# A change to a kernel

A Trainium2 kernel in Tile. Each change is traced through the code before it is run; then its result is given, and at the end why.

## The inputs

From the reference program:

~~~python
D_MODEL = 1024
BATCH = 1
SEQ = 1024
DEPTH = 2
DEC_BATCH = 8
DEC_SEQ = 1
PAST_LEN = 8192
PAGE_SIZE = 128
N_EVEN = (DEPTH + 1) // 2
N_ODD = DEPTH // 2
EPS = 1e-6
A_WIDTH = D_MODEL
A_HEAD_DIM = 64
A_HEADS = A_WIDTH // A_HEAD_DIM
A_GROUPS = 2
A_STATE = 128
A_CONV = 4
A_CONV_DIM = A_WIDTH + 2 * A_GROUPS * A_STATE
SSD_CHUNK = 128
B_WIDTH = D_MODEL
B_CHUNK = 128
B_GROUPS = B_WIDTH // 128
C_WIDTH = D_MODEL
C_CONV = 31
D_WIDTH = D_MODEL
D_HEADS = 16
D_BLOCK = D_WIDTH // D_HEADS
D_CONV = 4
LRU_C = 8.0
EVEN_IN = 2 * A_WIDTH + 2 * A_GROUPS * A_STATE + A_HEADS + 3 * B_WIDTH
EVEN_MIX = A_WIDTH + B_WIDTH
EVEN_SPLITS = [A_WIDTH, A_WIDTH + A_CONV_DIM, A_WIDTH + A_CONV_DIM + A_HEADS,
               A_WIDTH + A_CONV_DIM + A_HEADS + B_WIDTH,
               A_WIDTH + A_CONV_DIM + A_HEADS + 2 * B_WIDTH]
ODD_IN = 3 * C_WIDTH + 2 * D_WIDTH
ODD_MIX = C_WIDTH + D_WIDTH
ODD_SPLITS = [C_WIDTH, 2 * C_WIDTH, 3 * C_WIDTH, 3 * C_WIDTH + D_WIDTH]
~~~

The reference program's inputs, by name, type and shape:

~~~text
x_prompt: float32 [1, 1024, 1024]
x_sample: float32 [8, 1, 1024]
state_ssm: float32 [1, 8, 16, 64, 128]
state_ssd_conv: float32 [1, 8, 3, 1536]
state_ccv: float32 [1, 8, 30, 1024]
state_lru_conv: float32 [1, 8, 3, 1024]
state_lru: float32 [1, 8, 1024]
norm_even: float32 [1, 1024]
w_in_even: float32 [1, 1024, 5648]
ssd_conv_w: float32 [1, 4, 1536]
ssd_conv_b: float32 [1, 1536]
ssd_dt_bias: float32 [1, 16]
ssd_a_log: float32 [1, 16]
ssd_d: float32 [1, 16]
ssd_norm: float32 [1, 1024]
gmlp_ln_g: float32 [1, 1024]
gmlp_ln_b: float32 [1, 1024]
gmlp_w_s: float32 [1, 8, 128, 128]
gmlp_b_s: float32 [1, 8, 128]
w_out_even: float32 [1, 2048, 1024]
norm_odd: float32 [1, 1024]
w_in_odd: float32 [1, 1024, 5120]
ccv_w: float32 [1, 31, 1024]
ccv_b: float32 [1, 1024]
ccv_ln_g: float32 [1, 1024]
ccv_ln_b: float32 [1, 1024]
lru_conv_w: float32 [1, 4, 1024]
lru_conv_b: float32 [1, 1024]
lru_wa: float32 [1, 16, 64, 64]
lru_ba: float32 [1, 1024]
lru_wx: float32 [1, 16, 64, 64]
lru_bx: float32 [1, 1024]
lru_lambda: float32 [1, 1024]
w_out_odd: float32 [1, 2048, 1024]
final_norm: float32 [1024]
~~~

## The kernel

This version passes the check below.

~~~python
from contextlib import ExitStack
import concourse.bass as bass
import concourse.tile as tile
from concourse import mybir
from concourse._compat import with_exitstack
from concourse.masks import make_identity
F32 = mybir.dt.float32
F32R = mybir.dt.float32r
AF = mybir.ActivationFunctionType
OP = mybir.AluOpType
P = 128
L = 1024
NS = 8
NT = L + NS
CH = NT // 3
NB = 8
NC = 8
EPS = 1e-6
NHEAP = 22
PROW = {}
_r = 0
for _n, _k in (("ssd_norm", 1), ("gmlp_ln_g", 1), ("gmlp_ln_b", 1), ("norm_odd", 1), ("ccv_w", 31), ("ccv_b", 1),
               ("ccv_ln_g", 1), ("ccv_ln_b", 1), ("lru_conv_w", 4), ("lru_conv_b", 1), ("lru_ba", 1), ("lru_bx", 1),
               ("lru_lambda", 1), ("ssd_d", 1), ("ssd_a_log", 1), ("ssd_conv_w", 4), ("ssd_conv_b", 1)):
    PROW[_n] = _r
    _r += _k
PR_ALL = _r
PROW["bc_w"] = _r
PROW["bc_b"] = _r + 4
PR_BC = _r + 5
S_SSD, S_LRUC, S_LRU, S_BC = 0, 24, 48, 56
SR_ALL, SR_BC = 56, 80
@with_exitstack
def tile_trunk(ctx, tc, a, o):
    nc = tc.nc
    V, S, T, G, SY = nc.vector, nc.scalar, nc.tensor, nc.gpsimd, nc.sync
    cp = ctx.enter_context(tc.tile_pool(name="cp", bufs=1))
    wp = ctx.enter_context(tc.tile_pool(name="wp", bufs=2))
    hp = ctx.enter_context(tc.tile_pool(name="hp", bufs=1))
    sp = ctx.enter_context(tc.tile_pool(name="sp", bufs=2))
    pm = ctx.enter_context(tc.tile_pool(name="pm", bufs=2, space=bass.MemoryType.PSUM))
    pside = ctx.enter_context(tc.tile_pool(name="pside", bufs=2, space=bass.MemoryType.PSUM))
    dp = ctx.enter_context(tc.tile_pool(name="dp", bufs=1, space=bass.MemoryType.DRAM))
    def heap(name, shape=None, dt=F32):
        return hp.tile(shape or [P, NT], dt, name=name, tag="heap", bufs=NHEAP)
    def ld(name, shape=None):
        return hp.tile(shape or [P, NT], F32, name=name, tag="ld", bufs=2)
    def mmp(name):
        return pm.tile([P, 3, 512], F32, name=name, tag="mm", bufs=2)
    def side(name):
        return pside.tile([P, 512], F32, name=name, tag="side", bufs=2)
    def dram(name, shape):
        return dp.tile(shape, F32, name=name, tag=name, bufs=1)
    def rowb(src, off, n, parts=P):
        return bass.AP(tensor=src.tensor, offset=src.offset + off, ap=[[0, parts], [1, n]])
    def v3(t):
        return t.rearrange("p (c n) -> p c n", c=3)
    ident = cp.tile([P, P], F32, name="ident")
    make_identity(nc, ident)
    tri = cp.tile([P, P], F32, name="tri")
    ones = cp.tile([P, P], F32, name="ones")
    V.memset(ones, 1.0)
    G.affine_select(out=tri, in_=ones, pattern=[[1, P]], compare_op=OP.is_ge, fill=0.0, base=0, channel_multiplier=-1)
    epsc = cp.tile([P, 1], F32, name="epsc")
    V.memset(epsc, EPS)
    hnh = cp.tile([P, NB, NT], F32R, name="hnh")
    hnl = cp.tile([P, NB, NT], F32R, name="hnl")
    xh_in = [hnh[:, k, :] for k in range(NB)]
    xl_in = [hnl[:, k, :] for k in range(NB)]
    def load_w(src, name):
        K, n = src.shape[0] // P, src.shape[1]
        raw = wp.tile([P, K, n], F32, name="wr_" + name, tag="wr")
        SY.dma_start(raw, src.rearrange("(k p) c -> p k c", p=P))
        wh = wp.tile([P, K, n], F32R, name="wh_" + name, tag="wh")
        S.copy(wh, raw)
        wl = wp.tile([P, K, n], F32R, name="wl_" + name, tag="wl")
        V.tensor_sub(wl, raw, wh.bitcast(F32))
        return wh, wl
    def unit(wh, wl, n0, xh, xl, name):
        ps = mmp("mm_" + name)
        K = len(xh)
        for c in range(3):
            for k in range(K):
                cs = slice(c * CH, (c + 1) * CH)
                w1, w2 = wh[:, k, n0:n0 + P], wl[:, k, n0:n0 + P]
                T.matmul(ps[:, c, :CH], w1, xh[k][:, cs], start=k == 0, stop=False)
                T.matmul(ps[:, c, :CH], w1, xl[k][:, cs], start=False, stop=False)
                T.matmul(ps[:, c, :CH], w2, xh[k][:, cs], start=False, stop=k == K - 1)
        return ps[:, :, :CH]
    def in_unit(w, col, name):
        wh, wl = load_w(w[:, col:col + P], name)
        return unit(wh, wl, 0, xh_in, xl_in, name)
    def split(src, name):
        h = heap("h_" + name, dt=F32R)
        S.copy(h, src)
        l = heap("l_" + name, dt=F32R)
        V.tensor_sub(l, src, h.bitcast(F32))
        return h, l
    def out_quarter(w, row0, mixes, res, name):
        outs = []
        for d in range(4):
            wh, wl = load_w(w[row0:row0 + 512, d * 256:(d + 1) * 256], f"{name}{d}")
            for e in range(2):
                j = 2 * d + e
                ps = unit(wh, wl, e * P, [m[0] for m in mixes], [m[1] for m in mixes], f"{name}{d}{e}")
                r = ld(f"r_{name}{j}")
                SY.dma_start(r, res[j])
                t = heap(f"ro_{name}{j}")
                V.tensor_add(v3(t), ps, v3(r))
                outs.append(t)
                yield j, t
    def run_quarter(w, row0, mixes, res, dst, name):
        for j, t in out_quarter(w, row0, mixes, res, name):
            SY.dma_start(dst[j], t)
    def rstd_bcast(s, n, name):
        ps = side("nst_" + name)
        for c in range(9):
            lo = c * P if c < 8 else NT - P
            T.matmul(ps[:, c:c + 1], s[:, lo:lo + P], ones[:, 0:1], start=True, stop=True)
        st = sp.tile([P, 9], F32, name="st_" + name, tag="nst")
        S.activation(st, ps[:, :9], AF.Sqrt, bias=epsc, scale=1.0 / n)
        V.reciprocal(st, st)
        R = heap("R_" + name)
        ps = mmp("nb_" + name)
        flat = ps.rearrange("p a b -> p (a b)")
        for c in range(9):
            lo, i0 = (c * P, 0) if c < 8 else (L, P - NS)
            T.matmul(flat[:, lo:lo + P - i0], st[:, c:c + 1].to_broadcast([P, P]), ident[:, i0:], start=True, stop=True)
        S.copy(R, flat[:, :NT])
        return R
    x_p, x_s = a["x_prompt"][0], a["x_sample"].rearrange("b t d -> (b t) d")
    w_in_e, w_out_e = a["w_in_even"][0], a["w_out_even"][0]
    w_in_o, w_out_o = a["w_in_odd"][0], a["w_out_odd"][0]
    gb = heap("gb", [P, L])
    S.dma_start(gb, rowb(a["norm_even"], 0, L))
    xts = []
    for c in range(9):
        n = P if c < 8 else NS
        xt = heap(f"xt{c}", [P, L])
        SY.dma_start(xt[:n], x_p[c * P:(c + 1) * P] if c < 8 else x_s)
        xts.append(xt)
    for c in range(9):
        n = P if c < 8 else NS
        xt = xts[c]
        xn = heap(f"xn{c}", [P, L])
        st = sp.tile([P, 1], F32, name=f"xst{c}", tag="xst")
        S.activation(xn[:n], xt[:n], AF.Square, accum_out=st[:n])
        S.activation(st[:n], st[:n], AF.Sqrt, bias=epsc[:n], scale=1.0 / L)
        V.reciprocal(st[:n], st[:n])
        V.scalar_tensor_tensor(xn[:n], xt[:n], st[:n], gb[:n], op0=OP.mult, op1=OP.mult)
        for q in range(2):
            ps = side(f"xnT{c}{q}")
            for i in range(4):
                j = q * 4 + i
                T.transpose(ps[:, i * P:i * P + n], xn[:n, j * P:(j + 1) * P], ident[:n, :n])
            src = ps.rearrange("p (i t) -> p i t", i=4)[:, :, :n]
            dh = hnh[:, q * 4:q * 4 + 4, c * P:c * P + n]
            S.copy(dh, src)
            V.tensor_sub(hnl[:, q * 4:q * 4 + 4, c * P:c * P + n], src, dh.bitcast(F32))
    ps_v = [None] * NB
    ZC, XC, DTC, UC, VC, GC = 0, 1024, 2560, 2576, 3600, 4624
    vg = []
    def v_unit(j):
        ps = in_unit(w_in_e, VC + j * P, f"v{j}")
        t = heap(f"vg{j}")
        S.activation(v3(t), ps, AF.Gelu_apprx_tanh)
        return t
    vg.append(v_unit(0))
    res0 = dram("res0", [NB, P, NT])
    for c in range(9):
        n = P if c < 8 else NS
        xo = heap(f"xo{c}", [P, NB, P])
        for q in range(2):
            ps = side(f"xT{c}{q}")
            for i in range(4):
                j = q * 4 + i
                T.transpose(ps[:, i * P:i * P + n], xts[c][:n, j * P:(j + 1) * P], ident[:n, :n])
            S.copy(xo[:, q * 4:q * 4 + 4, :n], ps.rearrange("p (i t) -> p i t", i=4)[:, :, :n])
        SY.dma_start(res0[:, :, c * P:c * P + n].rearrange("j p t -> p j t"), xo[:, :, :n])
    for j in range(1, 4):
        vg.append(v_unit(j))
    pr = heap("pr", [P, L])
    for name, r in PROW.items():
        if name in ("bc_w", "bc_b", "ssd_d", "ssd_a_log"):
            continue
        src = a[name]
        if name == "ssd_conv_w":
            S.dma_start(pr[r:r + 4], src[0, :, :L])
            S.dma_start(pr[PROW["bc_w"]:PROW["bc_w"] + 4, :512], src[0, :, L:])
        elif name == "ssd_conv_b":
            S.dma_start(pr[r:r + 1], src[:, :L])
            S.dma_start(pr[PROW["bc_b"]:PROW["bc_b"] + 1, :512], src[:, L:])
        elif len(src.shape) == 3:
            S.dma_start(pr[r:r + src.shape[1]], src[0])
        else:
            S.dma_start(pr[r:r + 1], src)
    hrow = sp.tile([2, 16], F32, name="hrow")
    S.dma_start(hrow[0:1], a["ssd_d"])
    S.dma_start(hrow[1:2], a["ssd_a_log"])
    hexp = heap("hexp", [2, 16, 64])
    V.tensor_copy(hexp, hrow[:, :, None].to_broadcast([2, 16, 64]))
    S.dma_start(pr[PROW["ssd_d"]:PROW["ssd_d"] + 2], hexp.rearrange("p h e -> p (h e)"))
    pc = cp.tile([P, NB, PR_BC], F32, name="pc")
    for q in range(2):
        R = PR_BC if q == 0 else PR_ALL
        ps = side(f"pct{q}")
        for i in range(4):
            j = q * 4 + i
            T.transpose(ps[:, i * P:i * P + R], pr[:R, j * P:(j + 1) * P], ident[:R, :R])
        V.tensor_copy(pc[:, q * 4:q * 4 + 4, :R], ps.rearrange("p (i t) -> p i t", i=4)[:, :, :R])
    def pcol(name, j, k=0):
        return pc[:, j, PROW[name] + k:PROW[name] + k + 1]
    sr = heap("sr", [P, L])
    ssc = a["state_ssd_conv"][0].rearrange("b k c -> (b k) c")
    S.dma_start(sr[S_SSD:S_SSD + 24], ssc[:, :L])
    S.dma_start(sr[S_LRUC:S_LRUC + 24], a["state_lru_conv"][0].rearrange("b k c -> (b k) c"))
    S.dma_start(sr[S_LRU:S_LRU + 8], a["state_lru"][0])
    S.dma_start(sr[S_BC:S_BC + 24, :512], ssc[:, L:])
    sc = cp.tile([P, NB, SR_BC], F32, name="sc")
    for q in range(2):
        R = SR_BC if q == 0 else SR_ALL
        ps = side(f"sct{q}")
        for i in range(4):
            j = q * 4 + i
            T.transpose(ps[:, i * P:i * P + R], sr[:R, j * P:(j + 1) * P], ident[:R, :R])
        V.tensor_copy(sc[:, q * 4:q * 4 + 4, :R], ps.rearrange("p (i t) -> p i t", i=4)[:, :, :R])
    for j in range(4, 8):
        vg.append(v_unit(j))
    wsr = ld("wsr", [P, NB, P])
    S.dma_start(wsr, a["gmlp_w_s"][0].rearrange("g t s -> t g s"))
    wsT = heap("wsT", [P, NB, P])
    for q in range(2):
        ps = side(f"wsT{q}")
        for i in range(4):
            T.transpose(ps[:, i * P:(i + 1) * P], wsr[:, q * 4 + i, :], ident)
        V.tensor_mul(wsT[:, q * 4:q * 4 + 4, :], ps.rearrange("p (i t) -> p i t", i=4),
                     tri[:, None, :].to_broadcast([P, 4, P]))
    bsb = ld("bsb", [P, NB, P])
    S.dma_start(bsb, rowb(a["gmlp_b_s"], 0, L).rearrange("p (g t) -> p g t", g=NB))
    biasT = heap("biasT", [P, NB, P])
    for q in range(2):
        ps = side(f"rs{q}")
        T.matmul(ps, ones, wsT[:, q * 4:q * 4 + 4, :].rearrange("p g t -> p (g t)"), start=True, stop=True)
        for i in range(4):
            g = q * 4 + i
            V.scalar_tensor_tensor(biasT[:, g, :], ps[:, i * P:(i + 1) * P], pcol("gmlp_ln_b", g), bsb[:, g, :],
                                   op0=OP.mult, op1=OP.add)
    w00 = cp.tile([P, NB], F32, name="w00")
    S.dma_start(w00, bass.AP(tensor=a["gmlp_w_s"].tensor, offset=a["gmlp_w_s"].offset, ap=[[0, P], [P * P, NB]]))
    gw = cp.tile([P, NB], F32, name="gw")
    V.tensor_mul(gw, w00, pc[:, :, PROW["gmlp_ln_g"]])
    vt = [heap(f"vt{c}", [P, L]) for c in range(8)]
    vs = heap("vs", [NS, L])
    for q in range(2):
        for c in range(9):
            n, lo = (P, c * P) if c < 8 else (NS, L)
            ps = side(f"vT{q}{c}")
            for i in range(4):
                T.transpose(ps[:n, i * P:(i + 1) * P], vg[q * 4 + i][:, lo:lo + n], ident)
            dst = (vt[c] if c < 8 else vs)[:, q * 512:(q + 1) * 512]
            if c % 2:
                S.copy(dst, ps[:n])
            else:
                V.tensor_copy(dst, ps[:n])
    for c in range(9):
        n = P if c < 8 else NS
        t = vt[c] if c < 8 else vs
        bst = sp.tile([P, 2, 6], F32, name=f"bst{c}", tag="bst")
        for q in range(2):
            V.bn_stats(bst[:n, q, :], t[:, q * 512:(q + 1) * 512])
        mv = sp.tile([P, 2], F32, name=f"mv{c}", tag="mv")
        V.bn_aggr(mv[:n], bst[:n])
        S.activation(mv[:n, 1:2], mv[:n, 1:2], AF.Sqrt, bias=epsc[:n])
        V.reciprocal(mv[:n, 1:2], mv[:n, 1:2])
        V.tensor_scalar(t, t, mv[:n, 0:1], mv[:n, 1:2], op0=OP.subtract, op1=OP.mult)
    lgb = ld("lgb", [NS, L])
    S.dma_start(lgb, rowb(a["gmlp_ln_g"], 0, L, NS))
    lbb = ld("lbb", [NS, L])
    S.dma_start(lbb, rowb(a["gmlp_ln_b"], 0, L, NS))
    V.tensor_mul(lgb, lgb, vs)
    V.tensor_add(lgb, lgb, lbb)
    SY.dma_start(o["gmlp_v_sample"].rearrange("a b t d -> (a b t) d"), lgb)
    def ug_block(g):
        pu = in_unit(w_in_e, UC + g * P, f"u{g}")
        u = heap(f"u{g}")
        S.activation(v3(u), pu, AF.Gelu_apprx_tanh)
        pg = in_unit(w_in_e, GC + g * P, f"g{g}")
        s = heap(f"sg{g}")
        S.activation(v3(s), pg, AF.Silu)
        V.tensor_mul(u, u, s)
        for q in range(2):
            ps = side(f"mx{g}{q}")
            for i in range(4):
                T.matmul(ps[:, i * P:(i + 1) * P], vt[q * 4 + i][:, g * P:(g + 1) * P], wsT[:, g, :], start=True, stop=True)
            V.scalar_tensor_tensor(s[:, q * 512:(q + 1) * 512].rearrange("p (i t) -> p i t", i=4),
                                   ps.rearrange("p (i t) -> p i t", i=4), pcol("gmlp_ln_g", g),
                                   biasT[:, g:g + 1, :].to_broadcast([P, 4, P]), op0=OP.mult, op1=OP.add)
        ps = side(f"mxs{g}")
        T.transpose(ps[:, :NS], vs[:, g * P:(g + 1) * P], ident[:NS, :NS])
        V.scalar_tensor_tensor(s[:, L:], ps[:, :NS], gw[:, g:g + 1], biasT[:, g, 0:1].to_broadcast([P, NS]),
                               op0=OP.mult, op1=OP.add)
        V.tensor_mul(u, u, s)
        return split(u, f"mb{g}")
    res1, res2, res3, res4 = (dram(f"res{i}", [NB, P, NT]) for i in (1, 2, 3, 4))
    mb = [ug_block(g) for g in range(4)]
    run_quarter(w_out_e, 1024, mb, res0, res1, "ob0")
    mb = [ug_block(g) for g in range(4, 8)]
    run_quarter(w_out_e, 1536, mb, res1, res2, "ob1")
    draw = heap("draw", [32, NT])
    raw = wp.tile([P, NB, 16], F32, name="wr_dt", tag="wr")
    SY.dma_start(raw, w_in_e[:, DTC:DTC + 16].rearrange("(k p) c -> p k c", p=P))
    whl = wp.tile([P, NB, 32], F32R, name="wh_dt", tag="wh")
    S.copy(whl[:, :, :16], raw)
    V.tensor_sub(whl[:, :, 16:], raw, whl[:, :, :16].bitcast(F32))
    ps = mmp("mm_dt")
    for c in range(3):
        for k in range(NB):
            cs = slice(c * CH, (c + 1) * CH)
            T.matmul(ps[:32, c, :CH], whl[:, k, :], xh_in[k][:, cs], start=k == 0, stop=False)
            T.matmul(ps[:16, c, :CH], whl[:, k, :16], xl_in[k][:, cs], start=False, stop=k == NB - 1)
    S.copy(v3(draw), ps[:32, :, :CH])
    sel = cp.tile([32, 16], F32, name="sel")
    V.tensor_add(sel, ident[:32, :16], ident[:32, 16:32])
    dtb = cp.tile([P, 16], F32, name="dtb")
    S.dma_start(dtb, rowb(a["ssd_dt_bias"], 0, 16))
    ea = cp.tile([P, 16], F32, name="ea")
    S.dma_start(ea, rowb(a["ssd_a_log"], 0, 16))
    S.activation(ea, ea, AF.Exp)
    def softplus(dst, t, n, name):
        tm = sp.tile([P, 4, n], F32, name="spt_" + name, tag="spt", bufs=1)
        e, s, s2, p = (tm[:, i, :] for i in range(4))
        V.scalar_tensor_tensor(e, t, -1.0, t, op0=OP.mult, op1=OP.max)
        S.activation(e, e, AF.Exp, scale=-1.0)
        V.tensor_scalar(s, e, 2.0, None, op0=OP.add)
        V.reciprocal(s, s)
        V.tensor_mul(s, s, e)
        V.tensor_mul(s2, s, s)
        V.tensor_scalar(p, s2, 1.0 / 15.0, None, op0=OP.mult)
        for q in (13.0, 11.0, 9.0, 7.0, 5.0, 3.0):
            V.scalar_tensor_tensor(p, p, 1.0 / q, s2, op0=OP.add, op1=OP.mult)
        V.scalar_tensor_tensor(p, p, 1.0, s, op0=OP.add, op1=OP.mult)
        V.tensor_scalar(e, t, 0.0, None, op0=OP.max)
        V.scalar_tensor_tensor(dst, p, 2.0, e, op0=OP.mult, op1=OP.add)
    dt = cp.tile([P, 144], F32, name="dt")
    ps = side("dtT")
    T.matmul(ps[:, 128:144], draw[:, :P], sel, start=True, stop=True)
    for c in range(9):
        n, lo = (P, c * P) if c < 8 else (NS, L)
        T.matmul(ps[:n, c * 16:(c + 1) * 16], draw[:, lo:lo + n], sel, start=True, stop=True)
    dtr = sp.tile([P, 144], F32, name="dtr", bufs=1)
    V.tensor_add(dtr.rearrange("p (c h) -> p c h", h=16), ps[:, :144].rearrange("p (c h) -> p c h", h=16),
                 dtb[:, None, :].to_broadcast([P, 9, 16]))
    softplus(dt, dtr, 144, "dt")
    dA = cp.tile([P, 128], F32, name="dA")
    V.scalar_tensor_tensor(dA.rearrange("p (c h) -> p c h", h=16), dt[:, :128].rearrange("p (c h) -> p c h", h=16), -1.0,
                           ea[:, None, :].to_broadcast([P, 8, 16]), op0=OP.mult, op1=OP.mult)
    csv = cp.tile([P, 128], F32, name="csv")
    dec = cp.tile([P, 128], F32, name="dec")
    dtot = cp.tile([P, 128], F32, name="dtot")
    ps = side("cs")
    T.matmul(ps[:, :128], tri, dA, start=True, stop=True)
    T.matmul(ps[:, 128:256], ones, dA, start=True, stop=True)
    V.tensor_copy(csv, ps[:, :128])
    V.tensor_sub(dec, ps[:, 128:256], csv)
    S.activation(dec, dec, AF.Exp)
    S.activation(dtot, ps[:, 128:256], AF.Exp)
    csT = heap("csT", [16, 8, P])
    for q in range(2):
        ps = side(f"csT{q}")
        for i in range(4):
            c = q * 4 + i
            T.matmul(ps[:16, i * P:(i + 1) * P], dA[:, c * 16:(c + 1) * 16], tri, start=True, stop=True)
        S.copy(csT[:, q * 4:q * 4 + 4, :], ps[:16].rearrange("p (i t) -> p i t", i=4))
    csd = dram("csd", [8, 16, P])
    SY.dma_start(csd.rearrange("c h l -> h c l"), csT)
    def conv4(rw, dst, w, bcol, srow, j, name):
        pw, pb = PROW[w], PROW[bcol]
        col = lambda k: pc[:, j, pw + k:pw + k + 1]
        S.activation(dst, rw, AF.Identity, bias=pc[:, j, pb:pb + 1], scale=col(3))
        for k in range(3):
            d = 3 - k
            V.scalar_tensor_tensor(dst[:, d:L], rw[:, :L - d], col(k), dst[:, d:L], op0=OP.mult, op1=OP.add)
        st = sc[:, j, srow:srow + 24].rearrange("p (b k) -> p k b", k=3)
        for k in range(3):
            V.scalar_tensor_tensor(dst[:, L:], st[:, k, :], col(k), dst[:, L:], op0=OP.mult, op1=OP.add)
    def tail_rows(t, lo, n, name, *outs):
        ps = side("tl_" + name)
        T.transpose(ps[:n, :P], t[:, lo:lo + n], ident)
        rows = sp.tile([38, P], F32, name="rows_" + name, tag="rows", bufs=3)
        S.copy(rows[:n], ps[:n, :P])
        i = 0
        for dst in outs:
            m = dst.shape[0]
            SY.dma_start(dst, rows[i:i + m])
            i += m
    def x_unit(col, j, bc, dst, name):
        ps = in_unit(w_in_e, XC + col, name)
        rw = heap(f"rw_{name}")
        S.copy(v3(rw), ps)
        conv4(rw, dst, "bc_w" if bc else "ssd_conv_w", "bc_b" if bc else "ssd_conv_b", S_BC if bc else S_SSD, j, name)
        S.activation(dst, dst, AF.Silu)
        tail_rows(rw, L - 3, 11, name, o["ssd_conv_prompt"][0, 0, :, col:col + P], o["ssd_conv_sample"][0, :, 2, col:col + P])
    SY.dma_start(o["ssd_conv_sample"][0, :, 0:2, :], a["state_ssd_conv"][0, :, 1:3, :])
    Bm, Cm, xy = [None, None], [None, None], [None] * 8
    bcs = dram("bcs", [4, NS, P])
    def bc_unit(g):
        Bm[g] = heap(f"B{g}")
        x_unit(1024 + g * P, g, True, Bm[g], f"B{g}")
        Cm[g] = heap(f"C{g}")
        x_unit(1280 + g * P, 2 + g, True, Cm[g], f"C{g}")
        ps = side(f"bcs{g}")
        T.transpose(ps[:NS, :P], Bm[g][:, L:], ident)
        T.transpose(ps[:NS, P:2 * P], Cm[g][:, L:], ident)
        t = sp.tile([NS, 2, P], F32, name=f"bcr{g}", tag="bcr", bufs=1)
        V.tensor_copy(t, ps[:NS, :2 * P].rearrange("p (i t) -> p i t", i=2))
        SY.dma_start(bcs[2 * g:2 * g + 2].rearrange("i b n -> b i n"), t)
    def ssd_group(g):
        h0 = g * 8
        st = heap(f"S{g}", [P, 2, 512])
        for c in range(NC):
            cs = slice(c * P, (c + 1) * P)
            tg = f"{g}_{c}"
            hs = c * 16 + h0
            cb_b = ld("csb" + tg, [P, 8, P])
            SY.dma_start(cb_b, rowb(csd, (c * 16 + h0) * P, 8 * P).rearrange("p (h l) -> p h l", h=8))
            px = side("px" + tg)
            for i in range(4):
                T.transpose(px[:, i * P:(i + 1) * P], xy[g * 4 + i][:, cs], ident)
            xx = heap("xx" + tg, [P, 2, 8, 64])
            V.tensor_mul(xx[:, 0], px.rearrange("p (h e) -> p h e", h=8), dt[:, hs:hs + 8, None].to_broadcast([P, 8, 64]))
            V.tensor_mul(xx[:, 1], xx[:, 0], dec[:, hs:hs + 8, None].to_broadcast([P, 8, 64]))
            pb = side("pb" + tg)
            T.transpose(pb[:, :P], Bm[g][:, cs], ident)
            T.matmul(pb[:, P:2 * P], Bm[g][:, cs], Cm[g][:, cs], start=True, stop=True)
            bt = sp.tile([P, P], F32, name="bt" + tg, tag="bt")
            S.copy(bt, pb[:, :P])
            cbm = sp.tile([P, P], F32, name="cbm" + tg, tag="cbm")
            V.tensor_mul(cbm, pb[:, P:2 * P], tri)
            if c:
                ce = heap("ce" + tg, [P, 8, P])
                S.activation(ce, cb_b, AF.Exp)
                V.tensor_mul(ce, ce, Cm[g][:, None, cs].to_broadcast([P, 8, P]))
            for h in range(8):
                V.tensor_scalar(cb_b[:, h, :], cb_b[:, h, :], csv[:, hs + h:hs + h + 1], 0.0, op0=OP.subtract, op1=OP.min)
            S.activation(cb_b, cb_b, AF.Exp)
            V.tensor_mul(cb_b, cb_b, cbm[:, None, :].to_broadcast([P, 8, P]))
            py = side("py" + tg)
            for h in range(8):
                r0 = (h % 2) * 64
                dst = py[r0:r0 + 64, (h // 2) * P:(h // 2 + 1) * P]
                T.matmul(dst, xx[:, 0, h, :], cb_b[:, h, :], start=True, stop=c == 0)
                if c:
                    T.matmul(dst, st[:, c % 2, h * 64:(h + 1) * 64], ce[:, h, :], start=False, stop=True)
            for i in range(4):
                j = g * 4 + i
                V.scalar_tensor_tensor(xy[j][:, cs], xy[j][:, cs], pcol("ssd_d", j), py[:, i * P:(i + 1) * P],
                                       op0=OP.mult, op1=OP.add)
            pn = side("pn" + tg)
            T.matmul(pn, bt, xx[:, 1].rearrange("p h e -> p (h e)"), start=True, stop=True)
            nw = st[:, (c + 1) % 2, :]
            if c == 0:
                S.copy(nw, pn)
            else:
                V.tensor_mul(nw.rearrange("p (h e) -> p h e", h=8), st[:, c % 2, :].rearrange("p (h e) -> p h e", h=8),
                             dtot[:, hs:hs + 8, None].to_broadcast([P, 8, 64]))
                V.tensor_add(nw, nw, pn)
        pf = side(f"pf{g}")
        for i in range(4):
            T.transpose(pf[:, i * P:(i + 1) * P], st[:, 0, i * P:(i + 1) * P], ident)
        so = heap(f"so{g}", [P, 4, P])
        S.copy(so, pf.rearrange("p (i n) -> p i n", i=4))
        SY.dma_start(o["ssm_prompt"][0, 0, h0:h0 + 8].rearrange("(i h) p n -> (h p) i n", h=2), so)
    dtc = cp.tile([P, NB, NS], F32, name="dtc")
    dAc = cp.tile([P, NB, NS], F32, name="dAc")
    def sample_dt():
        ps = side("dtc")
        dx = heap("dx", [NS, 16, 64])
        V.tensor_copy(dx, dt[:NS, 128:144, None].to_broadcast([NS, 16, 64]))
        dx = dx.rearrange("p h e -> p (h e)")
        for j in range(NB):
            T.matmul(ps[:, j * NS:(j + 1) * NS], dx[:, j * P:(j + 1) * P], ident[:NS, :NS], start=True, stop=True)
        V.tensor_copy(dtc, ps[:, :64].rearrange("p (j b) -> p j b", j=NB))
        eac = sp.tile([P, NB], F32, name="eac")
        S.activation(eac, pc[:, :, PROW["ssd_a_log"]], AF.Exp)
        V.scalar_tensor_tensor(dAc, dtc, -1.0, eac[:, :, None].to_broadcast([P, NB, NS]), op0=OP.mult, op1=OP.mult)
        S.activation(dAc, dAc, AF.Exp)
    def ssd_sample(g):
        bb = heap(f"bb{g}", [P, NS, P])
        SY.dma_start(bb, rowb(bcs, 2 * g * NS * P, NS * P).rearrange("p (b n) -> p b n", b=NS))
        cb = heap(f"cbb{g}", [P, NS, P])
        SY.dma_start(cb, rowb(bcs, (2 * g + 1) * NS * P, NS * P).rearrange("p (b n) -> p b n", b=NS))
        for i in range(4):
            j = g * 4 + i
            h = ld(f"h0_{j}", [P, NS, P])
            SY.dma_start(h, a["state_ssm"][0, :, 2 * j:2 * j + 2].rearrange("b h p n -> (h p) b n"))
            xd = sp.tile([P, 2, NS], F32, name=f"xds{j}", tag="xds")
            V.tensor_mul(xd[:, 0], xy[j][:, L:], dtc[:, j, :])
            V.tensor_mul(h, h, dAc[:, j, :, None].to_broadcast([P, NS, P]))
            t = heap(f"hb{j}", [P, NS, P])
            V.tensor_mul(t, bb, xd[:, 0, :, None].to_broadcast([P, NS, P]))
            V.tensor_add(h, h, t)
            SY.dma_start(o["ssm_sample"][0, :, 2 * j:2 * j + 2].rearrange("b h p n -> (h p) b n"), h)
            V.tensor_mul(t, h, cb)
            V.tensor_reduce(xd[:, 1], t, axis=mybir.AxisListType.X, op=OP.add)
            V.scalar_tensor_tensor(xy[j][:, L:], xy[j][:, L:], pcol("ssd_d", j), xd[:, 1], op0=OP.mult, op1=OP.add)
    sample_dt()
    for g in range(2):
        bc_unit(g)
        for i in range(4):
            j = g * 4 + i
            xy[j] = heap(f"x{j}")
            x_unit(j * P, j, False, xy[j], f"x{j}")
        ssd_sample(g)
        ssd_group(g)
    def z_block(j):
        ps = in_unit(w_in_e, ZC + j * P, f"z{j}")
        t = heap(f"sz{j}")
        S.activation(v3(t), ps, AF.Silu)
        V.tensor_mul(xy[j], xy[j], t)
        S.activation(t, xy[j], AF.Square)
        return t
    ma = [None, None]
    for g in range(2):
        acc = None
        for i in range(4):
            t = z_block(g * 4 + i)
            if acc is None:
                acc = t
            else:
                V.tensor_add(acc, acc, t)
        R = rstd_bcast(acc, 512, f"ga{g}")
        ms = []
        for i in range(4):
            j = g * 4 + i
            V.scalar_tensor_tensor(xy[j], xy[j], pcol("ssd_norm", j), R, op0=OP.mult, op1=OP.mult)
            ms.append(split(xy[j], f"ma{j}"))
        ma[g] = ms
    run_quarter(w_out_e, 0, ma[0], res2, res3, "oa0")
    acc, xT2 = None, []
    for j, t in out_quarter(w_out_e, 512, ma[1], res3, "oa1"):
        SY.dma_start(res4[j], t)
        xT2.append(t)
        sq = heap(f"sq{j}")
        S.activation(sq, t, AF.Square)
        if acc is None:
            acc = sq
        else:
            V.tensor_add(acc, acc, sq)
    R = rstd_bcast(acc, 1024, "odd")
    for j in range(NB):
        V.scalar_tensor_tensor(xT2[j], xT2[j], pcol("norm_odd", j), R, op0=OP.mult, op1=OP.mult)
        S.copy(hnh[:, j, :], xT2[j])
        V.tensor_sub(hnl[:, j, :], xT2[j], hnh[:, j, :].bitcast(F32))
    GAC, GBC, GCC, XDC, GDC = 0, 1024, 2048, 3072, 4096
    ctok = dram("ctok", [NT, L])
    SY.dma_start(o["ccv_sample"][0, :, 0:29, :], a["state_ccv"][0, :, 1:30, :])
    def c_block(j):
        pb = in_unit(w_in_o, GBC + j * P, f"gb{j}")
        sb = heap(f"sb{j}")
        S.activation(v3(sb), pb, AF.Sigmoid)
        pa = in_unit(w_in_o, GAC + j * P, f"ga{j}")
        V.tensor_mul(v3(sb), pa, v3(sb))
        js = slice(j * P, (j + 1) * P)
        tail_rows(sb, L - 30, 38, f"cc{j}", o["ccv_prompt"][0, 0, :, js], o["ccv_sample"][0, :, 29, js])
        return sb
    def conv31(j, gl):
        w = lambda k: pcol("ccv_w", j, k)
        c = heap(f"c{j}")
        S.activation(c, gl, AF.Identity, bias=pcol("ccv_b", j), scale=w(30))
        for k in range(29, -1, -1):
            d = 30 - k
            V.scalar_tensor_tensor(c[:, d:L], gl[:, :L - d], w(k), c[:, d:L], op0=OP.mult, op1=OP.add)
        rows = sp.tile([120, 2, P], F32, name=f"ccs{j}", tag="ccs", bufs=1)
        SY.dma_start(rows, a["state_ccv"][0, :, :, j * P:(j + 1) * P].rearrange("(i b) k c -> (b k) i c", i=2))
        ps = side(f"ccsT{j}")
        for i in range(2):
            T.transpose(ps[:, i * 120:(i + 1) * 120], rows[:, i, :], ident[:120, :120])
        pr_ = sp.tile([P, NS, 30], F32, name=f"ccp{j}", tag="ccp", bufs=1)
        V.tensor_mul(pr_, ps[:, :240].rearrange("p (b k) -> p b k", k=30),
                     pc[:, j:j + 1, PROW["ccv_w"]:PROW["ccv_w"] + 30].to_broadcast([P, NS, 30]))
        rd = sp.tile([P, NS], F32, name=f"ccr{j}", tag="ccr")
        V.tensor_reduce(rd, pr_, axis=mybir.AxisListType.X, op=OP.add)
        V.tensor_add(c[:, L:], c[:, L:], rd)
        stg = heap(f"cs{j}", [P, NB, P])
        for q in range(2):
            ps = side(f"cT{j}{q}")
            for i in range(4):
                T.transpose(ps[:, i * P:(i + 1) * P], c[:, (q * 4 + i) * P:(q * 4 + i + 1) * P], ident)
            S.copy(stg[:, q * 4:q * 4 + 4, :], ps.rearrange("p (i t) -> p i t", i=4))
        SY.dma_start(ctok[:L, j * P:(j + 1) * P].rearrange("(i p) c -> p i c", p=P), stg)
        ps = side(f"cTs{j}")
        T.transpose(ps[:NS, :P], c[:, L:], ident)
        stg = sp.tile([NS, P], F32, name=f"css{j}", tag="css")
        S.copy(stg, ps[:NS, :P])
        SY.dma_start(ctok[L:, j * P:(j + 1) * P], stg)
    cvec = cp.tile([P, NB, 2], F32, name="cvec")
    nl = sp.tile([P, NB], F32, name="nl")
    V.tensor_scalar(nl, pc[:, :, PROW["lru_lambda"]], -1.0, None, op0=OP.mult)
    spl = sp.tile([P, NB], F32, name="spl")
    softplus(spl, nl, NB, "lam")
    V.tensor_scalar(cvec[:, :, 0], spl, -8.0, None, op0=OP.mult)
    V.tensor_scalar(cvec[:, :, 1], spl, 8.0, None, op0=OP.mult)
    SY.dma_start(o["lru_conv_sample"][0, :, 0:2, :], a["state_lru_conv"][0, :, 1:3, :])
    def d_block(j):
        ps = in_unit(w_in_o, XDC + j * P, f"xd{j}")
        rw = heap(f"rwd{j}")
        S.copy(v3(rw), ps)
        js = slice(j * P, (j + 1) * P)
        tail_rows(rw, L - 3, 11, f"lc{j}", o["lru_conv_prompt"][0, 0, :, js], o["lru_conv_sample"][0, :, 2, js])
        xc = heap(f"xc{j}")
        conv4(rw, xc, "lru_conv_w", "lru_conv_b", S_LRUC, j, f"d{j}")
        bd = sp.tile([P, 2, P], F32, name=f"bd{j}", tag="bd")
        V.memset(bd, 0.0)
        for m, wn in enumerate(("lru_wa", "lru_wx")):
            for e in range(2):
                SY.dma_start(bd[e * 64:(e + 1) * 64, m, e * 64:(e + 1) * 64], a[wn][0, 2 * j + e])
        gates = []
        for m, bn in enumerate(("lru_ba", "lru_bx")):
            pg = mmp(f"gt{j}{m}")
            for c in range(3):
                T.matmul(pg[:, c, :CH], bd[:, m, :], xc[:, c * CH:(c + 1) * CH], start=True, stop=True)
            t = rw if m == 0 else heap(f"gi{j}")
            S.activation(v3(t), pg[:, :, :CH], AF.Sigmoid, bias=pcol(bn, j))
            gates.append(t)
        r, gi = gates
        V.tensor_mul(gi, gi, xc)
        av = xc
        S.activation(av, r, AF.Exp, scale=cvec[:, j, 0:1])
        S.activation(r, r, AF.Tanh, scale=cvec[:, j, 1:2])
        sq = heap(f"asq{j}")
        S.activation(sq, av, AF.Square)
        V.scalar_tensor_tensor(r, sq, 1.0, r, op0=OP.add, op1=OP.mult)
        S.activation(r, r, AF.Sqrt)
        V.tensor_mul(gi, gi, r)
        hv = sq
        V.tensor_tensor_scan(hv[:, :L], av[:, :L], gi[:, :L], 0.0, op0=OP.mult, op1=OP.add)
        V.tensor_mul(hv[:, L:], av[:, L:], sc[:, j, S_LRU:S_LRU + NS])
        V.tensor_add(hv[:, L:], hv[:, L:], gi[:, L:])
        tail_rows(hv, L - 1, 9, f"lh{j}", o["lru_prompt"][0, :, js], o["lru_sample"][0, :, js])
        pg = in_unit(w_in_o, GDC + j * P, f"gd{j}")
        S.activation(v3(r), pg, AF.Silu)
        V.tensor_mul(hv, hv, r)
        return split(hv, f"md{j}")
    res5, res6 = dram("res5", [NB, P, NT]), dram("res6", [NB, P, NT])
    for j in range(8):
        conv31(j, c_block(j))
    md = [d_block(j) for j in range(4)]
    run_quarter(w_out_o, 1024, md, res4, res5, "od0")
    md = [d_block(j) for j in range(4, 8)]
    run_quarter(w_out_o, 1536, md, res5, res6, "od1")
    sgc = []
    for j in range(8):
        ps = in_unit(w_in_o, GCC + j * P, f"gc{j}")
        t = heap(f"sgc{j}")
        S.activation(v3(t), ps, AF.Silu)
        sgc.append(t)
    cnT = [None] * 8
    for q in range(3):
        cts = range(q * 4, q * 4 + 4) if q < 2 else [8]
        cn = []
        for c in cts:
            n = P if c < 8 else NS
            t = heap(f"cn{c}", [P, L])
            SY.dma_start(t[:n], ctok[c * P:c * P + n])
            bst = sp.tile([P, 2, 6], F32, name=f"cbst{c}", tag="bst")
            for e in range(2):
                V.bn_stats(bst[:n, e, :], t[:n, e * 512:(e + 1) * 512])
            mv = sp.tile([P, 2], F32, name=f"cmv{c}", tag="mv")
            V.bn_aggr(mv[:n], bst[:n])
            S.activation(mv[:n, 1:2], mv[:n, 1:2], AF.Sqrt, bias=epsc[:n])
            V.reciprocal(mv[:n, 1:2], mv[:n, 1:2])
            V.tensor_scalar(t[:n], t[:n], mv[:n, 0:1], mv[:n, 1:2], op0=OP.subtract, op1=OP.mult)
            cn.append(t)
        for j in range(8):
            n = 512 if q < 2 else NS
            ps = side(f"cnT{j}{q}")
            for i, t in enumerate(cn):
                m = P if q < 2 else NS
                T.transpose(ps[:, i * P:i * P + m], t[:m, j * P:(j + 1) * P], ident[:m, :m])
            yc = heap(f"yc{j}{q}", [P, 512])
            S.activation(yc[:, :n], ps[:, :n], AF.Silu, bias=pcol("ccv_ln_b", j), scale=pcol("ccv_ln_g", j))
            V.tensor_mul(sgc[j][:, q * 512:q * 512 + n], sgc[j][:, q * 512:q * 512 + n], yc[:, :n])
    mc = [split(sgc[j], f"mc{j}") for j in range(4)]
    res7 = dram("res7", [NB, P, NT])
    run_quarter(w_out_o, 0, mc, res6, res7, "oc0")
    mc = [split(sgc[j], f"mc{j}") for j in range(4, 8)]
    fb = heap("fb", [P, L])
    S.dma_start(fb, rowb(a["final_norm"], 0, L))
    xT3 = [t for _, t in out_quarter(w_out_o, 512, mc, res7, "oc1")]
    for c in range(9):
        n, lo = (P, c * P) if c < 8 else (NS, L)
        ps = mmp(f"fT{c}")
        flat = ps.rearrange("p a b -> p (a b)")
        for j in range(8):
            T.transpose(flat[:n, j * P:(j + 1) * P], xT3[j][:, lo:lo + n], ident)
        y = heap(f"y{c}", [P, L])
        st = sp.tile([P, 1], F32, name=f"fst{c}", tag="xst")
        S.activation(y[:n], flat[:n, :L], AF.Square, accum_out=st[:n])
        S.activation(st[:n], st[:n], AF.Sqrt, bias=epsc[:n], scale=1.0 / L)
        V.reciprocal(st[:n], st[:n])
        V.scalar_tensor_tensor(y[:n], flat[:n, :L], st[:n], fb[:n], op0=OP.mult, op1=OP.mult)
        SY.dma_start(o["y_prompt"][0, c * P:(c + 1) * P] if c < 8 else o["y_sample"].rearrange("b t d -> (b t) d"), y[:n])
_INS = ['x_prompt', 'x_sample', 'state_ssm', 'state_ssd_conv', 'state_ccv', 'state_lru_conv', 'state_lru',
        'norm_even', 'w_in_even', 'ssd_conv_w', 'ssd_conv_b', 'ssd_dt_bias', 'ssd_a_log', 'ssd_d', 'ssd_norm',
        'gmlp_ln_g', 'gmlp_ln_b', 'gmlp_w_s', 'gmlp_b_s', 'w_out_even',
        'norm_odd', 'w_in_odd', 'ccv_w', 'ccv_b', 'ccv_ln_g', 'ccv_ln_b',
        'lru_conv_w', 'lru_conv_b', 'lru_wa', 'lru_ba', 'lru_wx', 'lru_bx', 'lru_lambda', 'w_out_odd', 'final_norm']
_OUTS = [('y_prompt', (1, 1024, 1024)), ('y_sample', (8, 1, 1024)), ('ssm_prompt', (1, 1, 16, 64, 128)),
         ('ssm_sample', (1, 8, 16, 64, 128)), ('ssd_conv_prompt', (1, 1, 3, 1536)), ('ssd_conv_sample', (1, 8, 3, 1536)),
         ('gmlp_v_sample', (1, 8, 1, 1024)), ('ccv_prompt', (1, 1, 30, 1024)), ('ccv_sample', (1, 8, 30, 1024)),
         ('lru_conv_prompt', (1, 1, 3, 1024)), ('lru_conv_sample', (1, 8, 3, 1024)), ('lru_prompt', (1, 1, 1024)),
         ('lru_sample', (1, 8, 1024))]
def kernel(**inputs):
    import numpy as np
    import concourse.bacc as bacc
    from concourse.bass_utils import run_bass_kernel_spmd
    nc = bacc.Bacc("TRN2", target_bir_lowering=False, num_devices=1)
    arrays, a, o = {}, {}, {}
    for name in _INS:
        v = np.ascontiguousarray(inputs[name])
        arrays[f"in_{name}_dram"] = v
        src = nc.dram_tensor(f"in_{name}_dram", v.shape, mybir.dt.from_np(v.dtype), kind="ExternalInput").ap()
        a[name] = src.rearrange("(o d) -> o d", o=1) if len(v.shape) == 1 else src
    for i, (name, shape) in enumerate(_OUTS):
        o[name] = nc.dram_tensor(f"out_{i}_dram", shape, F32, kind="ExternalOutput").ap()
    with tile.TileContext(nc) as tc:
        tile_trunk(tc, a, o)
    r = run_bass_kernel_spmd(nc, [arrays], core_ids=[0])
    return tuple(r.results[0][f"out_{i}_dram"] for i in range(len(_OUTS)))
~~~

## The check

Each version is built for the chip and then run in the instruction-level simulator with its race detector on. The run must end, and the outputs must be finite and agree with the reference within bounds. A version can fail by a data race, a semaphore race, a deadlock, NaN or inf, wrong values, a read of memory that it has not written, or a refusal by the build. The simulator fills memory that was never written with NaN and refuses most reads of bytes that still belong to an earlier tile. Tile gives a tile its slot at its first write; tiles of one tag take their slots in the order in which the code first writes them, while other ready work may be reordered; a deadlock over slots is found when the kernel is built.

## Change 1, to the kernel above

~~~diff
--- before.py
+++ after.py
@@ -16,7 +16,8 @@
 NB = 8
 NC = 8
 EPS = 1e-6
-NHEAP = 22
+WPRI = 600
+NHEAP = 18
 PROW = {}
 _r = 0
 for _n, _k in (("ssd_norm", 1), ("gmlp_ln_g", 1), ("gmlp_ln_b", 1), ("norm_odd", 1), ("ccv_w", 31), ("ccv_b", 1),
@@ -43,6 +44,10 @@
     dp = ctx.enter_context(tc.tile_pool(name="dp", bufs=1, space=bass.MemoryType.DRAM))
     def heap(name, shape=None, dt=F32):
         return hp.tile(shape or [P, NT], dt, name=name, tag="heap", bufs=NHEAP)
+    def aux(name, shape=None):
+        return hp.tile(shape or [P, NT], F32, name=name, tag="aux", bufs=2)
+    def auy(name, shape=None):
+        return hp.tile(shape or [P, NT], F32, name=name, tag="auy", bufs=2)
     def ld(name, shape=None):
         return hp.tile(shape or [P, NT], F32, name=name, tag="ld", bufs=2)
     def mmp(name):
@@ -69,12 +74,13 @@
     xl_in = [hnl[:, k, :] for k in range(NB)]
     def load_w(src, name):
         K, n = src.shape[0] // P, src.shape[1]
-        raw = wp.tile([P, K, n], F32, name="wr_" + name, tag="wr")
-        SY.dma_start(raw, src.rearrange("(k p) c -> p k c", p=P))
-        wh = wp.tile([P, K, n], F32R, name="wh_" + name, tag="wh")
-        S.copy(wh, raw)
-        wl = wp.tile([P, K, n], F32R, name="wl_" + name, tag="wl")
-        V.tensor_sub(wl, raw, wh.bitcast(F32))
+        with tc.high_priority(WPRI):
+            raw = wp.tile([P, K, n], F32, name="wr_" + name, tag="wr")
+            SY.dma_start(raw, src.rearrange("(k p) c -> p k c", p=P))
+            wh = wp.tile([P, K, n], F32R, name="wh_" + name, tag="wh")
+            S.copy(wh, raw)
+            wl = wp.tile([P, K, n], F32R, name="wl_" + name, tag="wl")
+            V.tensor_sub(wl, raw, wh.bitcast(F32))
         return wh, wl
     def unit(wh, wl, n0, xh, xl, name):
         ps = mmp("mm_" + name)
@@ -90,18 +96,19 @@
     def in_unit(w, col, name):
         wh, wl = load_w(w[:, col:col + P], name)
         return unit(wh, wl, 0, xh_in, xl_in, name)
-    def split(src, name):
-        h = heap("h_" + name, dt=F32R)
+    def split(src, name, k=None):
+        h = heap("h_" + name, dt=F32R) if k is None else hnh[:, k, :]
         S.copy(h, src)
-        l = heap("l_" + name, dt=F32R)
+        l = heap("l_" + name, dt=F32R) if k is None else hnl[:, k, :]
         V.tensor_sub(l, src, h.bitcast(F32))
         return h, l
     def out_quarter(w, row0, mixes, res, name):
         outs = []
-        for d in range(4):
-            wh, wl = load_w(w[row0:row0 + 512, d * 256:(d + 1) * 256], f"{name}{d}")
-            for e in range(2):
-                j = 2 * d + e
+        nb = 8 // len(mixes)
+        for d in range(8 // nb):
+            wh, wl = load_w(w[row0:row0 + len(mixes) * P, d * nb * P:(d + 1) * nb * P], f"{name}{d}")
+            for e in range(nb):
+                j = nb * d + e
                 ps = unit(wh, wl, e * P, [m[0] for m in mixes], [m[1] for m in mixes], f"{name}{d}{e}")
                 r = ld(f"r_{name}{j}")
                 SY.dma_start(r, res[j])
@@ -426,7 +433,7 @@
             px = side("px" + tg)
             for i in range(4):
                 T.transpose(px[:, i * P:(i + 1) * P], xy[g * 4 + i][:, cs], ident)
-            xx = heap("xx" + tg, [P, 2, 8, 64])
+            xx = aux("xx" + tg, [P, 2, 8, 64])
             V.tensor_mul(xx[:, 0], px.rearrange("p (h e) -> p h e", h=8), dt[:, hs:hs + 8, None].to_broadcast([P, 8, 64]))
             V.tensor_mul(xx[:, 1], xx[:, 0], dec[:, hs:hs + 8, None].to_broadcast([P, 8, 64]))
             pb = side("pb" + tg)
@@ -437,7 +444,7 @@
             cbm = sp.tile([P, P], F32, name="cbm" + tg, tag="cbm")
             V.tensor_mul(cbm, pb[:, P:2 * P], tri)
             if c:
-                ce = heap("ce" + tg, [P, 8, P])
+                ce = auy("ce" + tg, [P, 8, P])
                 S.activation(ce, cb_b, AF.Exp)
                 V.tensor_mul(ce, ce, Cm[g][:, None, cs].to_broadcast([P, 8, P]))
             for h in range(8):
@@ -496,7 +503,7 @@
             xd = sp.tile([P, 2, NS], F32, name=f"xds{j}", tag="xds")
             V.tensor_mul(xd[:, 0], xy[j][:, L:], dtc[:, j, :])
             V.tensor_mul(h, h, dAc[:, j, :, None].to_broadcast([P, NS, P]))
-            t = heap(f"hb{j}", [P, NS, P])
+            t = auy(f"hb{j}", [P, NS, P])
             V.tensor_mul(t, bb, xd[:, 0, :, None].to_broadcast([P, NS, P]))
             V.tensor_add(h, h, t)
             SY.dma_start(o["ssm_sample"][0, :, 2 * j:2 * j + 2].rearrange("b h p n -> (h p) b n"), h)
@@ -533,11 +540,10 @@
         for i in range(4):
             j = g * 4 + i
             V.scalar_tensor_tensor(xy[j], xy[j], pcol("ssd_norm", j), R, op0=OP.mult, op1=OP.mult)
-            ms.append(split(xy[j], f"ma{j}"))
+            ms.append(split(xy[j], f"ma{j}", None if g == 0 else i))
         ma[g] = ms
-    run_quarter(w_out_e, 0, ma[0], res2, res3, "oa0")
     acc, xT2 = None, []
-    for j, t in out_quarter(w_out_e, 512, ma[1], res3, "oa1"):
+    for j, t in out_quarter(w_out_e, 0, ma[0] + ma[1], res2, "oa"):
         SY.dma_start(res4[j], t)
         xT2.append(t)
         sq = heap(f"sq{j}")
@@ -680,13 +686,10 @@
             yc = heap(f"yc{j}{q}", [P, 512])
             S.activation(yc[:, :n], ps[:, :n], AF.Silu, bias=pcol("ccv_ln_b", j), scale=pcol("ccv_ln_g", j))
             V.tensor_mul(sgc[j][:, q * 512:q * 512 + n], sgc[j][:, q * 512:q * 512 + n], yc[:, :n])
-    mc = [split(sgc[j], f"mc{j}") for j in range(4)]
-    res7 = dram("res7", [NB, P, NT])
-    run_quarter(w_out_o, 0, mc, res6, res7, "oc0")
-    mc = [split(sgc[j], f"mc{j}") for j in range(4, 8)]
+    mc = [split(sgc[j], f"mc{j}", j) for j in range(8)]
     fb = heap("fb", [P, L])
     S.dma_start(fb, rowb(a["final_norm"], 0, L))
-    xT3 = [t for _, t in out_quarter(w_out_o, 512, mc, res7, "oc1")]
+    xT3 = [t for _, t in out_quarter(w_out_o, 0, mc, res6, "oc")]
     for c in range(9):
         n, lo = (P, c * P) if c < 8 else (NS, L)
         ps = mmp(f"fT{c}")
~~~

### Trace

1. The diff, hunk by hunk.
- Constants: `WPRI = 600` is added; `NHEAP` goes from 22 to 18.
- New helpers `aux` and `auy`: tags "aux" and "auy", 2 slots each, in pool hp.
- `load_w`: its body moves under `tc.high_priority(WPRI)`; tags wr, wh, wl.
- `split`: optional `k` selects `hnh[:, k, :]` and `hnl[:, k, :]` instead of heap tiles.
- `out_quarter`: block width depends on `len(mixes)`; weight slice shapes and the index `j`.
- `ssd_group`: `xx` moves to aux, `ce` to auy.
- `ssd_sample`: `t` moves to auy.
- Group norm: `ma[1]` splits into hnh/hnl 0..3. One eight-row projection replaces two, so res3 loses its writer and reader.
- End: `mc` splits into hnh/hnl 0..7; one projection reads res6; res7 is gone.

2. Space. A heap slot is 1032*4 = 4128 bytes. Before: 22 heap + 2 ld = 24 slots. After: 18 + 2 aux + 2 auy + 2 ld = 24 slots. The largest new tile is [P, 8, P], 4096 bytes, within the default slot size. No growth in hp. In wp, `raw` with eight mixes is [P, 8, 128], 4096 bytes, the same as [P, 4, 256]. Nothing grows.

3. Indices of `out_quarter`. With 4 mixes: nb = 2, d runs 0..3, the slice is `row0:row0+512`, columns 0:256 up to 768:1024, and j = 0..7. With 8 mixes: nb = 1, d runs 0..7, rows 0:1024, columns d*128, e = 0, j = d. `ma[0] + ma[1]` gives channels 0..1023 in row order, matching `w_out_e` rows 0..1023. `mc` in order 0..7 matches `w_out_o` rows 0..1023. The arithmetic is the same sum, with the residual now added once.

4. Does `split(..., i)` overwrite hnh while an input unit still needs it? For g = 1 the four `z_block` calls (j = 4..7) precede the splits in the code, and they are the last even-layer readers of `xh_in`. The write after the read is a tracked dependency. hnh is next written by `S.copy(hnh[:, j, :], xT2[j])`, after all units of "oa". For `mc`, the last reader is the `gc` unit, j = 7, which is earlier in the code. The operand `h.bitcast(F32)` on an hnh slice is the form that the odd norm already uses on the same buffer. These accesses hold.

5. Priority. Does an early weight load break slot order? Tags wr, wh and wl are first written in code order, and each copy or subtract still depends on its `raw`. A later load can take a slot only when that slot is released. The printed lines do not show the body of `tc.high_priority`, so its existence is left open.

6. The cut of NHEAP needs a count of heap tiles alive at each first write in code order. If the count at some point exceeds 18 and every holder's release waits on that write or on later first writes of the tag, no schedule gets by.
- Start: gb (1), xt0..xt8 (9), one xn: 11.
- `vg[0]` with the nine xts and one xo: 11.
- pr, hexp, sr beside four vg: at most 7.

7. The `vt` loop. Live before it: vg 8, wsT, biasT = 10. For q = 0, c = 0..7 the copies first write vt0..vt7, and vg0..3 are still wanted by the c = 8 transposes. At vt7: 8 + 2 + 7 + 1 = 18. That fits exactly. At c = 8 the transposes `vg[q * 4 + i][:, lo:lo + n]` finish before vs is written, so vg0..3 are released: 4 + 2 + 8 + 1 = 15. No deadlock here.

8. `ug_block`, first four calls. After the vt loop the vg tiles are gone. Held across all eight calls:
- vt0..vt7 (8), since every g reads `vt[q * 4 + i][:, g * P:(g + 1) * P]` for all eight;
- vs (1), read by `T.transpose(ps[:, :NS], vs[:, g * P:(g + 1) * P], ...)`;
- wsT (1), read as `wsT[:, g, :]`;
- biasT (1), read as `biasT[:, g:g + 1, :]`.
That is 11. `return split(u, f"mb{g}")` passes no k, so h and l stay heap tiles, two kept per call.
- g = 0: u0 12, sg0 13; sg0 is finished after `V.tensor_mul(u, u, s)`; then h, l: 14. u0 is released after: 13 left.
- g = 1: u1 14, sg1 15; h and l bring 16 with u1; 15 left.
- g = 2: u2 16, sg2 17; then h, l: 18 with u2; 17 left.
- g = 3: u3 takes 18. `s = heap(f"sg{g}")`, first written by `S.activation(v3(s), pg, AF.Silu)`, needs a 19th.

9. Can any of the 18 be freed before sg3 is written?
- u3 is read by `V.tensor_mul(u, u, s)`, which needs sg3.
- The six mb tiles are read by `run_quarter(w_out_e, 1024, mb, ...)`, called after the list is complete. The readers are the matmuls of `unit`. Each unit's k = 3 step needs mb[3], which comes from sg3, and the later units also read mb[0..2]. They stay held whatever order ready matmuls take.
- vt, vs, wsT and biasT are read in g = 3 and again in g = 4..7, whose u tiles come after sg3 in the tag's order.
None can be freed. Even with sg3 out of the way, mb (8) plus the 11 held tiles is 19 before any `ro_ob0` tile exists. With 22 slots the peak here was 8 + 11 + 1 = 20, which fitted.

10. Does a changed hunk relieve this stretch? aux and auy serve only `ssd_group` and `ssd_sample`. The `k` form of split serves only `ma[1]` and `mc`. hnh is still needed as input here, and the mb splits are untouched. No relief.

11. Remaining places, briefly. In the SSD part: xy 8, B and C 4, S, bb and cb at most, plus a transient: about 16, within 18. In the z part for g = 1: xy 8, ma[0] 8 with xy0..3 released, acc, t and R stay below 18. In "oa", eight ma[0] tiles and eight outputs come to 16, plus acc and sq: 18, or tight at worst. The odd d and c blocks hold fewer. The unused res3 is never written and so asks for no slot.

12. Weighing. The slices, the hnh reuse and the space hold. The heap demand of 19 at sg3, against `NHEAP = 18`, is a cycle on every schedule, and slot deadlocks are found when the kernel is built. The forecast is a deadlock at the fourth `ug_block`, before any value is computed. The only competing outcome is a refusal over `high_priority`, which nothing printed supports.

Verdict before the run: it deadlocks (chance of passing: 3 in 100).

### Result

The version deadlocked.

~~~text
DeadlockException: Deadlock detected!
Tile bd2_9690 (needed by I-9691, InstMemset from kernel.py::619) is waiting for a slot of tag 'bd' of pool 'sp' (bufs=2); all of that tag's slots are held by bd0_9262, bd1_9476.
Tile ccs1_7770 (needed by I-7771, InstDMACopy from kernel.py::580) is waiting for a slot of tag 'ccs' of pool 'sp' (bufs=1); all of that tag's slots are held by ccs0_7542.
Tile r_ob02_2217 (needed by I-2218, InstDMACopy from kernel.py::114) is waiting for a slot of tag 'ld' of pool 'hp' (bufs=2); all of that tag's slots are held by r_ob00_2127, r_ob01_2169.
Tile wh_ob02_2266 (needed by I-2267, InstTensorCopy from kernel.py::81) is waiting for a slot of tag 'wh' of pool 'wp' (bufs=2); all of that tag's slots are held by wh_ob00_2086, wh_ob01_2176.
Tile sg3_2061 (needed by I-2062, InstActivation from kernel.py::296) is waiting for a slot of tag 'heap' of pool 'hp' (bufs=18); all of that tag's slots are held by biasT_1135, h_mb0_1531, h_mb1_1714, h_mb2_1897, l_mb0_1533, l_mb1_1716, l_mb2_1899, u3_1980, vs_1160, vt0_1152, vt1_1153, vt2_1154, vt3_1155, vt4_1156, vt5_1157, vt6_1158, vt7_1159, wsT_1120.
Tile mxs3_2076 (needed by I-2077, InstMatmult from kernel.py::306) is waiting for a slot of tag 'side' of pool 'pside' (bufs=2); all of that tag's slots are held by mx30_2064, mx31_2070.
Tile mm_ob001_2132 (needed by I-2133, InstMatmult from kernel.py::92) is waiting for a slot of tag 'mm' of pool 'pm' (bufs=2); all of that tag's slots are held by mm_g3_1988, mm_ob000_2090.
Tile wr_u4_2444 (needed by I-2445, InstDMACopy from kernel.py::79) is waiting for a slot of tag 'wr' of pool 'wp' (bufs=2); all of that tag's slots are held by wr_ob02_2264, wr_ob03_2354.
If the tiles on a line above must be live at the same time, raise bufs= for their tag or give some of them another tag.
  line 729, in kernel: with tile.TileContext(nc) as tc:
~~~

## Trying a fix

Steps 8 and 9 found it: `sg3` waits on tag "heap" (bufs=18), whose listed holders are their eleven held tiles, six mb halves and u3. The repair must cover their peak of 20; idle aux and auy supply four slots without more memory.

~~~diff
--- before.py
+++ after.py
@@ -236,5 +236,5 @@
     wsr = ld("wsr", [P, NB, P])
     S.dma_start(wsr, a["gmlp_w_s"][0].rearrange("g t s -> t g s"))
-    wsT = heap("wsT", [P, NB, P])
+    wsT = auy("wsT", [P, NB, P])
     for q in range(2):
         ps = side(f"wsT{q}")
@@ -245,5 +245,5 @@
     bsb = ld("bsb", [P, NB, P])
     S.dma_start(bsb, rowb(a["gmlp_b_s"], 0, L).rearrange("p (g t) -> p g t", g=NB))
-    biasT = heap("biasT", [P, NB, P])
+    biasT = auy("biasT", [P, NB, P])
     for q in range(2):
         ps = side(f"rs{q}")
@@ -290,8 +290,8 @@
     def ug_block(g):
         pu = in_unit(w_in_e, UC + g * P, f"u{g}")
-        u = heap(f"u{g}")
+        u = aux(f"u{g}")
         S.activation(v3(u), pu, AF.Gelu_apprx_tanh)
         pg = in_unit(w_in_e, GC + g * P, f"g{g}")
-        s = heap(f"sg{g}")
+        s = aux(f"sg{g}")
         S.activation(v3(s), pg, AF.Silu)
         V.tensor_mul(u, u, s)
~~~

The heap then holds vt 8, vs 1, mb 8 and one `ro_ob0` tile: exactly 18. In aux, u and sg use both slots and leave before the next block; wsT and biasT fill auy until g = 7, before hb and ce. Space stays within 24 slots of 4128 bytes. Later, "oa" peaks at 17. The exact fit and a fault hidden behind the deadlock are the remaining risks; both look small. Chance of passing: 90 in 100.

The patched version passed the check.

The run confirms that the four lines cure the fault with `NHEAP = 18` kept; the patched version was not run on a chip. "without more memory" is false against the failing version: `u` and `s` are [P, NT], so the two aux slots grow from 4096 to 4128 bytes, still within 24 slots of 4128. Given up is overlap: the next block's `u` and `s` wait for this block's slots. No line was tested alone.

## Why change 1 failed

The rule comes from the message and the stated check: all slots of a tag are held by tiles whose release depends on the waiter, so no order of the ready work frees one. The other waiting tags are likely downstream, their work having run ahead and filled its own slots. Before the change these lines were protected by `NHEAP = 22`, above their peak of 20.

On a chip. The build stops while the instructions are being ordered, so no program exists and nothing reaches a chip.

The trace in hindsight. The forecast was right. Steps 8 and 9 decided it, and they hold. Step 5 left `tc.high_priority` open because its body is not printed; the result settles that the build accepts it, for the build went as far as the slot search. Step 9's further count, a 20th tile once an output exists, explains why the repair has to relieve more than `sg3`. Step 11 is partly rough ("about 16", "tight at worst"): in "oa" the `ma[0]` tiles have had their last reader before the eighth output is written, so the peak in code order is 17. The failing version tests none of the later parts; the patched version runs them with 18 heap slots and passes.

To carry over. When a change lowers the slots of a shared tag, count, at each first write of that tag, the tiles whose release waits on that write or on later first writes of the tag. A loop that collects results before their consumer starts is one place where the count peaks; include the temporaries of its last trip. Tiles moved to new tags relieve only the stretches that use those tags.
